# A change to a kernel

A Trainium2 kernel in Tile. Each change is traced through the code before it is run; then its result is given, and at the end why.

## The reference

~~~python
import jax, jax.numpy as jnp
from jax import lax
import numpy as np
D_MODEL = 2048
BATCH = 1
SEQ = 256
DEPTH = 1
CHUNK = 64
Q_BLOCK = 128
N_BRANCH = 3
D_RNN = D_MODEL // 2
N_RNN_BLOCKS = 8
RNN_BLOCK = D_RNN // N_RNN_BLOCKS
CONV_WIDTH = 4
LRU_C = 8.0
N_HEADS = 8
HEAD_DIM = 128
D_ATTN = N_HEADS * HEAD_DIM
D_POOL = D_MODEL // 2
POOL_WINDOWS = (2, 4, 8, 16)
N_POOL_GROUPS = 4
POOL_GROUP = D_POOL // N_POOL_GROUPS
D_FF = ((-(-8 * D_MODEL // 3) + 255) // 256) * 256
NORM_EPS = 1e-6
IN_SIZES = (D_RNN, D_RNN, D_ATTN, D_ATTN, D_ATTN, N_HEADS, D_POOL, N_BRANCH * D_MODEL)
D_IN = D_RNN * 2 + D_ATTN * 3 + N_HEADS + D_POOL + N_BRANCH * D_MODEL
kernel_name = "hybrid_rglru_fox_pool_block"
def rms_norm(x, g):
    xf = x.astype(jnp.float32)
    y = xf * lax.rsqrt(jnp.mean(xf * xf, axis=-1, keepdims=True) + NORM_EPS)
    return (y * g.astype(jnp.float32)).astype(x.dtype)
def split_columns(p):
    offsets = []
    acc = 0
    for s in IN_SIZES[:-1]:
        acc += s
        offsets.append(acc)
    return jnp.split(p, offsets, axis=-1)
def causal_depthwise_conv(u, w, b):
    S = u.shape[1]
    up = jnp.pad(u, ((0, 0), (CONV_WIDTH - 1, 0), (0, 0)))
    out = b + up[:, 0:S] * w[0]
    for k in range(1, CONV_WIDTH):
        out = out + up[:, k:k + S] * w[k]
    return out
def rg_lru(u, w_r, b_r, w_i, b_i, lam):
    B, S, _ = u.shape
    ub = u.reshape(B, S, N_RNN_BLOCKS, RNN_BLOCK)
    r = jax.nn.sigmoid(jnp.einsum('bsnc,ncd->bsnd', ub, w_r).reshape(B, S, D_RNN) + b_r)
    i = jax.nn.sigmoid(jnp.einsum('bsnc,ncd->bsnd', ub, w_i).reshape(B, S, D_RNN) + b_i)
    log_a = (LRU_C * r.astype(jnp.float32)) * jax.nn.log_sigmoid(lam.astype(jnp.float32))
    a = jnp.exp(log_a)
    b_in = jnp.sqrt(-jnp.expm1(2.0 * log_a)) * (i * u).astype(jnp.float32)
    def combine(left, right):
        a1, b1 = left
        a2, b2 = right
        return a1 * a2, a2 * b1 + b2
    _, h = lax.associative_scan(combine, (a, b_in), axis=1)
    return h.astype(u.dtype)
def forgetting_attention(q, k, v, f_logit):
    B, S, H, Dh = q.shape
    nb = S // Q_BLOCK
    scale = Dh ** -0.5
    F = jnp.cumsum(jax.nn.log_sigmoid(f_logit.astype(jnp.float32)), axis=1).transpose(0, 2, 1)
    k_h = k.transpose(0, 2, 1, 3)
    v_h = v.transpose(0, 2, 1, 3)
    q_blocks = q.reshape(B, nb, Q_BLOCK, H, Dh).transpose(1, 0, 3, 2, 4)
    F_blocks = F.reshape(B, H, nb, Q_BLOCK).transpose(2, 0, 1, 3)
    k_pos = jnp.arange(S)
    def one_block(args):
        qb, Fq, blk = args
        s = jnp.einsum('bhqd,bhkd->bhqk', qb, k_h, preferred_element_type=jnp.float32) * scale
        s = s + Fq[..., None] - F[:, :, None, :]
        q_pos = blk * Q_BLOCK + jnp.arange(Q_BLOCK)
        s = jnp.where(q_pos[:, None] >= k_pos[None, :], s, -jnp.inf)
        p = jax.nn.softmax(s, axis=-1)
        return jnp.einsum('bhqk,bhkd->bhqd', p.astype(v_h.dtype), v_h)
    o = lax.map(one_block, (q_blocks, F_blocks, jnp.arange(nb)))
    return o.transpose(1, 0, 3, 2, 4).reshape(B, S, H * Dh)
def multiscale_pool(u, w_pool, scale):
    B, S, _ = u.shape
    uf = u.astype(jnp.float32).reshape(B, S, N_POOL_GROUPS, POOL_GROUP)
    cs = jnp.cumsum(uf, axis=1)
    t = jnp.arange(1, S + 1, dtype=jnp.float32)
    outs = []
    for g, w in enumerate(POOL_WINDOWS):
        c = cs[:, :, g]
        lagged = jnp.pad(c, ((0, 0), (w, 0), (0, 0)))[:, :S]
        cnt = jnp.minimum(t, w)[None, :, None]
        outs.append((c - lagged) / cnt - uf[:, :, g])
    pooled = jnp.stack(outs, axis=2).astype(u.dtype)
    y = jnp.einsum('bsgc,gcd->bsgd', pooled, w_pool).reshape(B, S, D_POOL)
    return y * scale
def hybrid_layer(x, g_mix, w_in, b_forget, conv_w, conv_b, w_rg, b_rg, w_ig, b_ig, lru_lambda,
                 w_pool, pool_scale, w_branch_rnn, w_branch_attn, w_branch_pool, w_out,
                 g_ffn, w_ffn_in, w_ffn_out):
    B, S, _ = x.shape
    h = rms_norm(x, g_mix)
    rnn_x, rnn_y, q, k, v, f_logit, pool_in, gate_logits = split_columns(h @ w_in)
    u = causal_depthwise_conv(rnn_x, conv_w, conv_b)
    y_a = jax.nn.gelu(rnn_y) * rg_lru(u, w_rg, b_rg, w_ig, b_ig, lru_lambda)
    y_b = forgetting_attention(q.reshape(B, S, N_HEADS, HEAD_DIM),
                               k.reshape(B, S, N_HEADS, HEAD_DIM),
                               v.reshape(B, S, N_HEADS, HEAD_DIM),
                               f_logit + b_forget)
    y_c = multiscale_pool(pool_in, w_pool, pool_scale)
    gates = jax.nn.sigmoid(gate_logits.astype(jnp.float32)).astype(x.dtype).reshape(B, S, N_BRANCH, D_MODEL)
    merged = (gates[:, :, 0] * (y_a @ w_branch_rnn)
              + gates[:, :, 1] * (y_b @ w_branch_attn)
              + gates[:, :, 2] * (y_c @ w_branch_pool))
    x = x + merged @ w_out
    h2 = rms_norm(x, g_ffn)
    gate, up = jnp.split(h2 @ w_ffn_in, 2, axis=-1)
    return x + (jax.nn.silu(gate) * up) @ w_ffn_out
def setup_inputs(seed: int = 0) -> dict:
    key = jax.random.key(seed)
    ks = jax.random.split(key, 24)
    f32 = jnp.float32
    nrm = lambda k, shape, s: jax.random.normal(k, shape, f32) * s
    a8 = jax.random.uniform(ks[10], (DEPTH, D_RNN), f32, 0.9, 0.999)
    a = a8 ** (1.0 / LRU_C)
    lru_lambda = jnp.log(a) - jnp.log1p(-a)
    return {
        "x": jax.random.normal(ks[0], (BATCH, SEQ, D_MODEL), f32),
        "g_mix": 1.0 + nrm(ks[1], (DEPTH, D_MODEL), 0.05),
        "w_in": nrm(ks[2], (DEPTH, D_MODEL, D_IN), D_MODEL ** -0.5),
        "b_forget": jax.random.uniform(ks[3], (DEPTH, N_HEADS), f32, 1.0, 4.0),
        "conv_w": nrm(ks[4], (DEPTH, CONV_WIDTH, D_RNN), CONV_WIDTH ** -0.5),
        "conv_b": nrm(ks[5], (DEPTH, D_RNN), 0.02),
        "w_rg": nrm(ks[6], (DEPTH, N_RNN_BLOCKS, RNN_BLOCK, RNN_BLOCK), RNN_BLOCK ** -0.5),
        "b_rg": nrm(ks[7], (DEPTH, D_RNN), 0.02),
        "w_ig": nrm(ks[8], (DEPTH, N_RNN_BLOCKS, RNN_BLOCK, RNN_BLOCK), RNN_BLOCK ** -0.5),
        "b_ig": nrm(ks[9], (DEPTH, D_RNN), 0.02),
        "lru_lambda": lru_lambda,
        "w_pool": nrm(ks[11], (DEPTH, N_POOL_GROUPS, POOL_GROUP, POOL_GROUP), POOL_GROUP ** -0.5),
        "pool_scale": 1.0 + nrm(ks[12], (DEPTH, D_POOL), 0.1),
        "w_branch_rnn": nrm(ks[13], (DEPTH, D_RNN, D_MODEL), D_RNN ** -0.5),
        "w_branch_attn": nrm(ks[14], (DEPTH, D_ATTN, D_MODEL), D_ATTN ** -0.5),
        "w_branch_pool": nrm(ks[15], (DEPTH, D_POOL, D_MODEL), D_POOL ** -0.5),
        "w_out": nrm(ks[16], (DEPTH, D_MODEL, D_MODEL), D_MODEL ** -0.5),
        "g_ffn": 1.0 + nrm(ks[17], (DEPTH, D_MODEL), 0.05),
        "w_ffn_in": nrm(ks[18], (DEPTH, D_MODEL, 2 * D_FF), D_MODEL ** -0.5),
        "w_ffn_out": nrm(ks[19], (DEPTH, D_FF, D_MODEL), D_FF ** -0.5),
        "g_final": 1.0 + nrm(ks[20], (D_MODEL,), 0.05),
    }
def reference(x, g_mix, w_in, b_forget, conv_w, conv_b, w_rg, b_rg, w_ig, b_ig, lru_lambda,
              w_pool, pool_scale, w_branch_rnn, w_branch_attn, w_branch_pool, w_out,
              g_ffn, w_ffn_in, w_ffn_out, g_final):
    for l in range(DEPTH):
        x = hybrid_layer(x, g_mix[l], w_in[l], b_forget[l], conv_w[l], conv_b[l], w_rg[l], b_rg[l],
                         w_ig[l], b_ig[l], lru_lambda[l], w_pool[l], pool_scale[l],
                         w_branch_rnn[l], w_branch_attn[l], w_branch_pool[l], w_out[l],
                         g_ffn[l], w_ffn_in[l], w_ffn_out[l])
    return rms_norm(x, g_final)
_drawn_inputs = setup_inputs
def setup_inputs(seed=0):
    import zlib
    import numpy as np
    out = dict(_drawn_inputs(seed))
    spreads = {}
    factors = {'b_rg': 63.911, 'b_ig': 40.289}
    for name, (base, spread) in spreads.items():
        noise = np.random.default_rng([zlib.crc32(name.encode()), seed]).standard_normal(out[name].shape)
        drawn = base * np.exp(spread * noise) if base else spread * noise
        out[name] = __import__('jax').numpy.asarray(drawn.astype(out[name].dtype))
    for name, factor in factors.items():
        out[name] = (out[name] * factor).astype(out[name].dtype)
    return out
~~~

## The kernel

This version passes the check below. Lines that stand in the diff are not repeated here, as marked.

~~~python
from contextlib import ExitStack
import concourse.bass as bass
import concourse.tile as tile
from concourse import mybir
from concourse._compat import with_exitstack
F32 = mybir.dt.float32
F32R = mybir.dt.float32r
AF = mybir.ActivationFunctionType
ALU = mybir.AluOpType
AX = mybir.AxisListType
P = 128
T = 256
D = 2048
KD = D // P
DB = 1024
KB = DB // P
H = 8
FF = 5632
NF = FF // P
EPS = 1e-6
WIN = (2, 4, 8, 16)
PADW = 16
# ... lines 23 to 28 stand in the diff
def block_kernel(ctx: ExitStack, tc: tile.TileContext, xT, vec,
                 wvf, wqk, wxy, wpi, wgate, wri, wpool, wbr, wout, wffi, wffo, out):
    nc = tc.nc
    V, S, G, PE = nc.vector, nc.scalar, nc.gpsimd, nc.tensor
    const = ctx.enter_context(tc.tile_pool(name="const", bufs=1))
    raw_p = ctx.enter_context(tc.tile_pool(name="raw", bufs=3))
    hl_p = ctx.enter_context(tc.tile_pool(name="hl", bufs=4))
    acc_p = ctx.enter_context(tc.tile_pool(name="acc", bufs=4, space=bass.MemoryType.PSUM))
    aux_p = ctx.enter_context(tc.tile_pool(name="aux", bufs=4, space=bass.MemoryType.PSUM))
    hT_p = ctx.enter_context(tc.tile_pool(name="hT", bufs=1))
    sm = ctx.enter_context(tc.tile_pool(name="sm", bufs=2))
    def acc():
        return acc_p.tile([P, 512], F32, name="acc")
    def aux(dt=F32):
        return aux_p.tile([P, 512], dt, name="aux")
    def load(src, n):
        r = raw_p.tile([P, RAW], F32, name="raw")
        nc.sync.dma_start(r[:, :n], src)
        return r
# ... lines 48 to 55 stand in the diff
        return [split(r, i * n, n) for i in range(parts)]
    def mm_t(ps, hi, lo, rhs, nk, first, last):
        for k in range(nk):
            w = slice(k * P, (k + 1) * P)
# ... lines 60 to 120 stand in the diff
    def log_sigmoid(dst, z, n, nm):
        ab = const.tile([P, n], F32, name=nm + "ab")
        w = const.tile([P, n], F32, name=nm + "w")
        a = const.tile([P, n], F32, name=nm + "a")
        V.scalar_tensor_tensor(ab, z, -1.0, z, ALU.mult, ALU.max)
        S.activation(ab, ab, AF.Exp, scale=-1.0)
        V.tensor_scalar_add(w, ab, 2.0)
        V.reciprocal(w, w)
        V.tensor_mul(ab, ab, w)
        V.tensor_mul(w, ab, ab)
        V.tensor_scalar_mul(a, w, 1.0 / 17.0)
        for c in (15, 13, 11, 9, 7, 5, 3):
            V.scalar_tensor_tensor(a, a, 1.0 / c, w, ALU.add, ALU.mult)
# ... lines 134 to 182 stand in the diff
    G.affine_select(out=ident_f, in_=ident_f, compare_op=ALU.not_equal, fill=1.0, base=0,
                    pattern=[[-1, P]], channel_multiplier=1)
    G.tensor_copy(ident, ident_f)
    mask = at_p.tile([P, 3 * P], F32, name="mask", bufs=1)
    G.memset(mask, 0.0)
    for c in (0, 2):
        G.affine_select(out=mask[:, c * P:(c + 1) * P], in_=mask[:, c * P:(c + 1) * P],
                        compare_op=ALU.is_ge, fill=MASKED, base=0, pattern=[[-1, P]],
                        channel_multiplier=1)
    tri = at_p.tile([P, 2, T], F32, name="tri", bufs=1)
    G.memset(tri, 1.0)
# ... lines 194 to 211 stand in the diff
        return hl
    off = (0, P)
    def scores(h, q, k):
        sc = aux()
        for t in range(2):
            n = (t + 1) * P
            o = sc[:, off[t]:off[t] + n]
            tq = slice(t * P, (t + 1) * P)
            tl = slice(T + t * P, T + (t + 1) * P)
# ... lines 221 to 228 stand in the diff
        pl = at_p.tile([P, 3 * P], F32R, name="pl")
        for t in range(2):
            c = slice(off[t], off[t] + (t + 1) * P)
            V.tensor_tensor_reduce(out=ns[:, c], in0=sc[:, c], in1=mask[:, c], scale=-1.0,
                                   scalar=3e38, op0=ALU.add, op1=ALU.min, accum_out=st[:, t:t + 1])
            S.activation(ns[:, c], ns[:, c], AF.Exp, bias=st[:, t:t + 1], scale=-1.0,
                         accum_out=st[:, 2 + t:3 + t])
        V.reciprocal(st[:, 4:6], st[:, 2:4])
        for t in range(2):
            c = slice(off[t], off[t] + (t + 1) * P)
            S.activation(ph[:, c], ns[:, c], AF.Copy, scale=st[:, 4 + t:5 + t])
            V.scalar_tensor_tensor(pl[:, c], ns[:, c], st[:, 4 + t:5 + t], ph[:, c].bitcast(F32),
                                   ALU.mult, ALU.subtract)
        return ph, pl
    def transposed(ph, pl):
        pT = []
        for nm, src in (("pTh", ph), ("pTl", pl)):
            tp = aux(F32R)
            for d in range(3):
                PE.transpose(tp[:, d * P:(d + 1) * P], src[:, d * P:(d + 1) * P], ident)
            dst = at_p.tile([P, 3 * P], F32R, name=nm)
            if nm == "pTh":
                S.copy(dst, tp[:, :3 * P].bitcast(F32))
            else:
                V.tensor_copy(dst, tp[:, :3 * P].bitcast(F32))
            pT.append(dst)
        return pT
    def values(h, pT):
        po = aux()
        hc = slice(h * P, (h + 1) * P)
        for t in range(2):
            o = po[:, t * P:T]
            c = slice(2 * t * P, (2 * t + 2 - t) * P)
            PE.matmul(o, lhsT=vhl[:, t, 0, hc], rhs=pT[0][:, c], start=t == 0, stop=False)
            PE.matmul(o, lhsT=vhl[:, t, 0, hc], rhs=pT[1][:, c], start=False, stop=False)
# ... lines 264 to 285 stand in the diff
        if prev is not None:
            values(h - 1, prev)
        p = scores(h, q, k)
        nk = qk_proj(h + 1, 1) if h + 1 < H else None
        prev = transposed(*p)
        q, k = nq, nk
    values(H - 1, prev)
    at_p.release()
    yAC_p = tc.alloc_tile_pool(name="yAC", bufs=1)
    yA = yAC_p.tile([P, KB, 2 * T], F32R, name="yA")
    yC = yAC_p.tile([P, KB, 2 * T], F32R, name="yC")
    sg_p = tc.alloc_tile_pool(name="sig", bufs=9)
    mx_p = tc.alloc_tile_pool(name="mix", bufs=1)
    def lru_in(g):
        px = mx_p.tile([P, 2, PADW + T], F32, name="px")
        py = mx_p.tile([P, 2, T], F32, name="py")
        G.memset(px[:, :, :PADW], 0.0)
        for s, dst in ((0, px[:, :, PADW:]), (1, py)):
# ... lines 304 to 316 stand in the diff
                                               ALU.mult, ALU.add)
                uh = mx_p.tile([P, 2, T], F32R, name="uh")
                ul = mx_p.tile([P, 2, T], F32R, name="ul")
# ... lines 320 to 327 stand in the diff
        return u, uh, ul, ga
    def lru_out(g, u, uh, ul, ga):
        rg = mx_p.tile([P, 2, PADW + T], F32, name="rg")[:, :, :T]
        ig = mx_p.tile([P, 2, PADW + T], F32, name="ig")[:, :, :T]
        (hi, lo), = pieces(wri[g], 512, 1)
        for b in range(2):
            n = 2 * g + b
            ps = aux()
            for s in range(2):
                o = ps[:, s * T:(s + 1) * T]
                w = slice((2 * s + b) * P, (2 * s + b + 1) * P)
                PE.matmul(o, lhsT=hi[:, w], rhs=uh[:, b, :], start=True, stop=False)
                PE.matmul(o, lhsT=hi[:, w], rhs=ul[:, b, :], start=False, stop=False)
# ... lines 341 to 355 stand in the diff
        V.tensor_mul(rc, rc, ig)
        for b in range(2):
            V.tensor_tensor_scan(rg[:, b, :], av[:, b, :], rc[:, b, :], 0.0, ALU.mult, ALU.add)
        V.scalar_tensor_tensor(rg, rg, 0.5, ga, ALU.mult, ALU.mult)
        cs = slice(2 * g, 2 * g + 2)
        S.copy(yA[:, cs, :T], rg)
        V.tensor_sub(yA[:, cs, T:], rg, yA[:, cs, :T].bitcast(F32))
    inv = const.tile([P, 4, PADW], F32, name="inv")
    for g, w in enumerate(WIN):
        G.memset(inv[:, g, :], 1.0 / w)
        for t in range(w - 1):
            G.memset(inv[:, g, t:t + 1], 1.0 / (t + 1))
    def pool_in(g):
        w = WIN[g]
        pin = mx_p.tile([P, 2, PADW + T], F32, name="pin")
        G.memset(pin[:, :, :PADW], 0.0)
# ... lines 372 to 378 stand in the diff
            G.tensor_add(nxt[:, :, first:], cur[:, :, first:], cur[:, :, first - sh:PADW + T - sh])
            cur, sh = nxt, sh * 2
            first += sh
        for b in range(2):
            G.tensor_mul(cur[:, b, PADW:2 * PADW], cur[:, b, PADW:2 * PADW], inv[:, g, :])
        V.tensor_sub(cur[:, :, PADW:2 * PADW], cur[:, :, PADW:2 * PADW], pin[:, :, PADW:2 * PADW])
        V.scalar_tensor_tensor(cur[:, :, 2 * PADW:], cur[:, :, 2 * PADW:], 1.0 / w,
                               pin[:, :, 2 * PADW:], ALU.mult, ALU.subtract)
        mh = mx_p.tile([P, 2, T], F32R, name="uh")
        ml = mx_p.tile([P, 2, T], F32R, name="ul")
        S.copy(mh, cur[:, :, PADW:])
        V.tensor_sub(ml, cur[:, :, PADW:], mh.bitcast(F32))
        return mh, ml
    def pool_out(g, mh, ml):
        (hi, lo), = pieces(wpool[g], 512, 1)
        ps = aux()
        for d in range(2):
            o = ps[:, d * T:(d + 1) * T]
            for c in range(2):
                w_ = slice(c * T + d * P, c * T + (d + 1) * P)
                PE.matmul(o, lhsT=hi[:, w_], rhs=mh[:, c, :], start=c == 0, stop=False)
                PE.matmul(o, lhsT=hi[:, w_], rhs=ml[:, c, :], start=False, stop=False)
                PE.matmul(o, lhsT=lo[:, w_], rhs=mh[:, c, :], start=False, stop=c == 1)
        for d in range(2):
            n = 2 * g + d
            o = ps[:, d * T:(d + 1) * T]
            sc_ = vecs[:, PS + n:PS + n + 1]
# ... lines 406 to 411 stand in the diff
        if g:
            pool_out(g - 1, *pool)
# ... lines 414 to 437 stand in the diff
        for b, y in enumerate((yB, yC, yA)):
            hi, lo = split(r3, b * 1024, 1024) if b < 2 else split(r1, 0, 1024)
            ps = acc()
# ... lines 441 to 453 stand in the diff
            S.square(sacc, xt[:, 0, :])
        else:
# ... lines 456 to 479 stand in the diff
    yB_p.release()
    ac_p = tc.alloc_tile_pool(name="act", bufs=1)
    act = ac_p.tile([P, NF, 2 * T], F32R, name="act")
# ... lines 483 to 488 stand in the diff
        V.tensor_mul(gt, gt, R2)
        S.activation(gt, gt, AF.Silu)
        evac_t(pu, up)
        G.tensor_mul(up, up, R2)
        V.tensor_mul(gt, gt, up)
# ... lines 494 to 499 stand in the diff
            n = min(16, NF - a)
            r = load(wffo[m, :, a * P:(a + n) * P], n * P)
            for c in range(0, n, 8):
# ... lines 503 to 519 stand in the diff
    return w.reshape(k, P, n, P).transpose(2, 1, 0, 3).reshape(n, P, k * P)
def kernel(**inputs):
    import numpy as np
    import concourse.bacc as _bacc
    from concourse.bass_utils import run_bass_kernel_spmd as _run
    a = {k: np.asarray(v) for k, v in inputs.items()}
    x = a["x"].reshape(T, D)
    w = a["w_in"].reshape(D, -1)
    def cols(name):
        return a[name].reshape(-1, P).T
    def pair(p, q):
        s = np.stack([p, q], axis=1)
        return s.reshape(-1, *s.shape[2:])
    vec = np.concatenate([
        cols("g_mix"), cols("g_ffn"), cols("conv_w"), cols("conv_b"), cols("b_rg"), cols("b_ig"),
        cols("lru_lambda"), cols("pool_scale"),
        np.broadcast_to(a["b_forget"].reshape(1, H), (P, H)), cols("g_final")], axis=1)
    V0, F0, G0 = 4 * DB, 5 * DB, 6 * DB + H
    wvf = w[:, V0:F0 + H].reshape(8, 2, P, 3 * VB).transpose(0, 2, 1, 3).reshape(8, P, RAW)
    sec = [_blocks(w[:, i * DB:(i + 1) * DB], KD) for i in range(4)]
    gate = [_blocks(w[:, G0 + i * D:G0 + (i + 1) * D], KD) for i in range(3)]
    rg = np.stack([a["w_rg"].reshape(8, P, P), a["w_ig"].reshape(8, P, P)])
    up = _blocks(a["w_ffn_in"].reshape(D, 2 * FF), KD)
    lay = {
        "xT": x.T.reshape(KD, P, T).transpose(1, 0, 2),
        "vec": vec,
        "wvf": wvf,
        "wqk": pair(sec[2], sec[3]),
        "wxy": pair(sec[0], sec[1]),
        "wpi": _blocks(w[:, F0 + H:G0], KD),
        "wgate": np.stack([gate[1], gate[2], gate[0]], axis=1).reshape(-1, P, D),
        "wri": rg.reshape(2, 4, 2, P, P).transpose(1, 3, 0, 2, 4).reshape(4, P, 512),
        "wpool": a["w_pool"].reshape(4, 2, P, T).transpose(0, 2, 1, 3).reshape(4, P, 512),
        "wbr": np.concatenate([_blocks(a[f"w_branch_{n}"].reshape(DB, D), KB)
                               for n in ("attn", "pool", "rnn")], axis=2),
        "wout": _blocks(a["w_out"].reshape(D, D), KD),
        "wffi": pair(up[:NF], up[NF:]),
        "wffo": _blocks(a["w_ffn_out"].reshape(FF, D), NF),
    }
    nc = _bacc.Bacc("TRN2", target_bir_lowering=False, num_devices=1)
    arrays, args = {}, []
    for name, v in lay.items():
        v = np.ascontiguousarray(v)
        arrays[f"in_{name}"] = v
        args.append(nc.dram_tensor(f"in_{name}", v.shape, mybir.dt.from_np(v.dtype),
                                   kind="ExternalInput").ap())
    args.append(nc.dram_tensor("out_0", (P, KD, T), F32, kind="ExternalOutput").ap())
    with tile.TileContext(nc) as tc:
        block_kernel(tc, *args)
    r = _run(nc, [arrays], core_ids=[0])
    got = r.results[0]["out_0"]
    return np.ascontiguousarray(got.transpose(2, 1, 0).reshape(1, T, D))
~~~

## The check

Each version is built for the chip and then run in the instruction-level simulator with its race detector on. The run must end, and the outputs must be finite and agree with the reference within bounds. A version can fail by a data race, a semaphore race, a deadlock, NaN or inf, wrong values, a read of memory that it has not written, or a refusal by the build. The simulator fills memory that was never written with NaN and refuses most reads of bytes that still belong to an earlier tile. Tile gives a tile its slot at its first write; tiles of one tag take their slots in the order in which the code first writes them, while other ready work may be reordered; a deadlock over slots is found when the kernel is built.

## Change 1, to the kernel above

~~~diff
--- before.py
+++ after.py
@@ -23,6 +23,10 @@
 VB = 344
 RAW = 2 * 3 * VB
 MASKED = -1e30
+KNORM = 6
+GATES = (2, 2, 2, 4)
+WARM = 8
+AHEAD = 200
 GM, GF, CW, CB, BR, BI, LM, PS, BF, GL = 0, 16, 32, 64, 72, 80, 88, 96, 104, 112
 NV = 128
 @with_exitstack
@@ -48,8 +52,9 @@
     def split(r, a, n):
         hi = hl_p.tile([P, RAW // 2], F32R, name="whi")
         lo = hl_p.tile([P, RAW // 2], F32R, name="wlo")
-        S.copy(hi[:, :n], r[:, a:a + n])
-        V.tensor_sub(lo[:, :n], r[:, a:a + n], hi[:, :n].bitcast(F32))
+        with tc.high_priority(offset=AHEAD):
+            S.copy(hi[:, :n], r[:, a:a + n])
+            V.tensor_sub(lo[:, :n], r[:, a:a + n], hi[:, :n].bitcast(F32))
         return hi, lo
     def pieces(src, n, parts):
         r = load(src, parts * n)
@@ -60,61 +65,69 @@
             PE.matmul(ps, lhsT=hi[:, w], rhs=rhs(k), start=first and k == 0, stop=False)
             PE.matmul(ps[:, :T], lhsT=lo[:, w], rhs=rhs(k)[:, :T], start=False,
                       stop=last and k == nk - 1)
-    def evac_t(ps, dst):
+    def mm_n(ps, hi, lo, rhs, nk, first, last):
+        for k in range(nk):
+            w = slice(k * P, (k + 1) * P)
+            o = ps[:, :T]
+            PE.matmul(o, lhsT=hi[:, w], rhs=rhs(k)[:, :T], start=first and k == 0, stop=False)
+            PE.matmul(o, lhsT=hi[:, w], rhs=rhs(k)[:, T:], start=False, stop=False)
+            PE.matmul(o, lhsT=lo[:, w], rhs=rhs(k)[:, :T], start=False, stop=last and k == nk - 1)
+    def evac_t(ps, dst, scale=1.0):
         tmp = sm.tile([P, T], F32, name="evt")
-        S.copy(tmp, ps[:, T:])
-        V.tensor_add(dst, ps[:, :T], tmp)
-    def proj_t(src, rhs):
-        ps = acc()
+        with tc.high_priority(offset=AHEAD):
+            if scale == 1.0:
+                S.copy(tmp, ps[:, T:])
+                V.tensor_add(dst, ps[:, :T], tmp)
+            else:
+                S.activation(tmp, ps[:, T:], AF.Copy, scale=scale)
+                V.scalar_tensor_tensor(dst, ps[:, :T], scale, tmp, ALU.mult, ALU.add)
+    def proj_t(src, rhs, bank=None):
+        ps = acc() if bank is None else bank
         for i, (hi, lo) in enumerate(pieces(src, 1024, 2)):
             mm_t(ps, hi, lo, lambda k, i=i: rhs(i * 8 + k), 8, i == 0, i == 1)
         return ps
     hT = hT_p.tile([P, KD, 2 * T], F32R, name="hT")
     vecs = const.tile([P, NV], F32, name="vecs")
-    Rq = const.tile([P, T], F32, name="Rq")
     x_p = ctx.enter_context(tc.tile_pool(name="x", bufs=1))
     xt = x_p.tile([P, KD, T], F32, name="xt")
     yB_p = tc.alloc_tile_pool(name="yB", bufs=1)
     yB = yB_p.tile([P, KB, 2 * T], F32R, name="yB")
+    at_p = tc.alloc_tile_pool(name="attn", bufs=2)
+    vhl = at_p.tile([P, 2, 2, DB], F32R, name="vhl", bufs=1)
     st_p = tc.alloc_tile_pool(name="start", bufs=1)
-    S.dma_start(vecs, vec)
+    nc.sync.dma_start(vecs, vec)
     ones = const.tile([P, P], F32, name="ones")
     G.memset(ones, 1.0)
-    part = st_p.tile([P, 2, T], F32, name="part")
-    wv = {}
-    def load_v(k):
-        wv[k] = raw_p.tile([P, RAW], F32, name="raw")
-        for c in range(2):
-            nc.sync.dma_start(wv[k][:, c * RAW // 2:(c + 1) * RAW // 2],
-                              wvf[k // 2, :, c * RAW // 2:(c + 1) * RAW // 2])
-    for k in range(0, KD, 2):
-        ks = slice(k, k + 2)
-        S.dma_start(xt[:, ks, :], xT[:, ks, :])
-        if k < 6:
-            load_v(k)
-        xg = st_p.tile([P, 2, T], F32, name="xg", bufs=2)
-        for c in range(2):
-            V.tensor_scalar_mul(xg[:, c, :], xt[:, k + c, :], vecs[:, GM + k + c:GM + k + c + 1])
-        S.copy(hT[:, ks, :T], xg)
-        V.tensor_sub(hT[:, ks, T:], xg, hT[:, ks, :T].bitcast(F32))
-        if k == 0:
-            G.tensor_mul(part, xt[:, ks, :], xt[:, ks, :])
-        else:
-            sq = st_p.tile([P, 2, T], F32, name="sq", bufs=2)
-            G.tensor_mul(sq, xt[:, ks, :], xt[:, ks, :])
+    part = st_p.tile([P, T], F32, name="part")
+    warm = aux()
+    for _ in range(WARM):
+        PE.matmul(warm[:, :P], lhsT=ones, rhs=ones, start=True, stop=True)
+    def prepare_x(k):
+        g_ = vecs[:, GM + k:GM + k + 1]
+        with tc.high_priority(offset=AHEAD):
+            S.activation(hT[:, k, :T], xt[:, k, :], AF.Copy, scale=g_)
+            V.scalar_tensor_tensor(hT[:, k, T:], xt[:, k, :], g_, hT[:, k, :T].bitcast(F32),
+                                   ALU.mult, ALU.subtract)
+        sq = part
+        if k:
+            sq = st_p.tile([P, T], F32, name="sq", bufs=2)
+        S.square(sq, xt[:, k, :])
+        if k:
             G.tensor_add(part, part, sq)
-    ssum = st_p.tile([P, T], F32, name="ssum")
-    G.tensor_add(ssum, part[:, 0, :], part[:, 1, :])
     def rsqrt_mean(dst, ss, n, pool, nm):
         ms = pool.tile([P, n], F32, name=nm[0])
         rt = pool.tile([P, n], F32, name=nm[1])
         r0 = pool.tile([P, n], F32, name="nr", bufs=1)
-        V.tensor_scalar(ms, ss, 1.0 / D, EPS, ALU.mult, ALU.add)
+        for i, part in enumerate(ss):
+            w = n // len(ss)
+            V.tensor_scalar(ms[:, i * w:(i + 1) * w], part, 1.0 / D, EPS, ALU.mult, ALU.add)
         S.sqrt(rt, ms)
         V.reciprocal(r0, rt)
         V.tensor_mul(rt, r0, r0)
         V.tensor_mul(rt, rt, ms)
         V.tensor_scalar(rt, rt, -0.5, 1.5, ALU.mult, ALU.add)
+        if dst is None:
+            return r0, rt
         V.tensor_mul(dst, r0, rt)
     def rhs_h(k):
         return hT[:, k, :]
@@ -134,49 +147,6 @@
         V.scalar_tensor_tensor(a, a, 1.0, ab, ALU.add, ALU.mult)
         V.tensor_scalar_min(w, z, 0.0)
         V.scalar_tensor_tensor(dst, a, -2.0, w, ALU.mult, ALU.add)
-    ps = [[(acc if j < 2 else aux)() for _ in range(2)] for j in range(3)]
-    for k in range(0, KD, 2):
-        if k not in wv:
-            load_v(k)
-        r = wv.pop(k)
-        for c in range(2):
-            hi, lo = split(r, c * RAW // 2, RAW // 2)
-            for j in range(3):
-                w = slice(j * VB, (j + 1) * VB)
-                for t in range(2):
-                    xh = hT[:, k + c, t * P:(t + 1) * P]
-                    xl = hT[:, k + c, T + t * P:T + (t + 1) * P]
-                    o = ps[j][t][:, :VB]
-                    PE.matmul(o, lhsT=xh, rhs=hi[:, w], start=k + c == 0, stop=False)
-                    PE.matmul(o, lhsT=xh, rhs=lo[:, w], start=False, stop=False)
-                    PE.matmul(o, lhsT=xl, rhs=hi[:, w], start=False, stop=k + c == KD - 1)
-    pss = aux()
-    PE.matmul(pss[:, :T], lhsT=ones, rhs=ssum, start=True, stop=True)
-    for t in range(2):
-        PE.matmul(pss[:, T + t:T + t + 1], lhsT=ssum[:, t * P:(t + 1) * P], rhs=ones[:, :1],
-                  start=True, stop=True)
-    Rall = const.tile([P, T + 2], F32, name="Rall")
-    rsqrt_mean(Rall, pss[:, :T + 2], T + 2, st_p, ("r1ms", "r1rt"))
-    Rrow = Rall[:, :T]
-    rcol = Rall[:, T:]
-    V.tensor_scalar_mul(Rq, Rrow, float(P) ** -0.5)
-    st_p.release()
-    s2 = const.tile([P, KB], F32, name="s2")
-    log_sigmoid(s2, vecs[:, LM:LM + KB], KB, "lm")
-    V.tensor_scalar_mul(s2, s2, -4.0)
-    at_p = tc.alloc_tile_pool(name="attn", bufs=2)
-    vhl = at_p.tile([P, 2, 2, DB], F32R, name="vhl", bufs=1)
-    fl = const.tile([P, 2, H], F32, name="fl")
-    for j in range(3):
-        n = VB if j < 2 else DB - 2 * VB
-        for t in range(2):
-            cs = slice(j * VB, j * VB + n)
-            S.activation(vhl[:, t, 0, cs], ps[j][t][:, :n], AF.Copy, scale=rcol[:, t:t + 1])
-            V.scalar_tensor_tensor(vhl[:, t, 1, cs], ps[j][t][:, :n], rcol[:, t:t + 1],
-                                   vhl[:, t, 0, cs].bitcast(F32), ALU.mult, ALU.subtract)
-            if j == 2:
-                V.scalar_tensor_tensor(fl[:, t, :], ps[j][t][:, n:n + H], rcol[:, t:t + 1],
-                                       vecs[:, BF:BF + H], ALU.mult, ALU.add)
     ident_f = at_p.tile([P, P], F32, name="ident_f", bufs=1)
     ident = const.tile([P, P], F32R, name="ident")
     G.memset(ident_f, 0.0)
@@ -194,18 +164,86 @@
     for t in range(2):
         G.affine_select(out=tri[:, t, :], in_=tri[:, t, :], compare_op=ALU.is_ge, fill=0.0,
                         base=-t * P, pattern=[[1, T]], channel_multiplier=-1)
-    sel = at_p.tile([P, H, T], F32R, name="sel", bufs=1)
-    nsel = at_p.tile([P, H, P], F32R, name="nsel", bufs=1)
-    for o, v in ((sel, 1.0), (nsel, -1.0)):
+    LF = at_p.tile([P, H, T], F32R, name="LF", bufs=1)
+    RF = at_p.tile([P, H, T], F32R, name="RF", bufs=1)
+    for o, v, first in ((LF, -1.0, 64), (RF, 1.0, 0)):
         G.memset(o.bitcast(F32), 0.0)
-        for base in (0, -32):
+        for base in (-first, -first - 32):
             G.affine_select(out=o, in_=o, compare_op=ALU.not_equal, fill=v, base=base,
-                            pattern=[[-1, H], [0, o.shape[2]]], channel_multiplier=1)
-    def qk_proj(h, s):
-        ps = proj_t(wqk[2 * h + s], rhs_h)
+                            pattern=[[-1, H], [0, T]], channel_multiplier=1)
+    ps = [[(acc if j < 2 else aux)() for _ in range(2)] for j in range(3)]
+    rcol = const.tile([P, 2], F32, name="rcol")
+    def stats():
+        pss = aux()
+        PE.matmul(pss[:, :T], lhsT=ones, rhs=part, start=True, stop=True)
+        for t in range(2):
+            PE.matmul(pss[:, T + t:T + t + 1], lhsT=part[:, t * P:(t + 1) * P], rhs=ones[:, :1],
+                      start=True, stop=True)
+        Rall = st_p.tile([P, T + 2], F32, name="Rall")
+        rsqrt_mean(Rall, [pss[:, :T + 2]], T + 2, st_p, ("r1ms", "r1rt"))
+        G.tensor_copy(rcol, Rall[:, T:])
+        return Rall[:, :T]
+    def normalise(k):
+        g_ = vecs[:, GM + k:GM + k + 1]
+        xn = st_p.tile([P, T], F32, name="xn", bufs=2)
+        G.tensor_mul(xn, xt[:, k, :], Rrow)
+        S.activation(hT[:, k, :T], xn, AF.Copy, scale=g_)
+        V.scalar_tensor_tensor(hT[:, k, T:], xn, g_, hT[:, k, :T].bitcast(F32), ALU.mult, ALU.subtract)
+    W3 = 3 * VB
+    loaded = normal = 0
+    for k in range(0, KD, 2):
+        r = raw_p.tile([P, RAW], F32, name="raw")
+        for c in range(2):
+            ahead = k + c if k < 2 else min(KD - 1, 2 * k + c)
+            new = range(loaded, ahead + 1)
+            for kx in new:
+                nc.sync.dma_start(xt[:, kx, :], xT[:, kx, :])
+            loaded = max(loaded, ahead + 1)
+            step = W3 if k + c else VB
+            for a in range(c * W3, (c + 1) * W3, step):
+                nc.sync.dma_start(r[:, a:a + step], wvf[k // 2, :, a:a + step])
+            for kx in new:
+                prepare_x(kx)
+        if k == KNORM:
+            Rrow = stats()
+        for c in range(2):
+            step = W3 if k + c else VB
+            for a in range(0, W3, step):
+                hi, lo = split(r, c * W3 + a, step)
+                for j in range(a // VB, (a + step) // VB):
+                    w = slice(j * VB - a, (j + 1) * VB - a)
+                    for t in range(2):
+                        xh = hT[:, k + c, t * P:(t + 1) * P]
+                        xl = hT[:, k + c, T + t * P:T + (t + 1) * P]
+                        o = ps[j][t][:, :VB]
+                        PE.matmul(o, lhsT=xh, rhs=hi[:, w], start=k + c == 0, stop=False)
+                        PE.matmul(o, lhsT=xh, rhs=lo[:, w], start=False, stop=False)
+                        PE.matmul(o, lhsT=xl, rhs=hi[:, w], start=False, stop=k + c == KD - 1)
+        if k >= KNORM:
+            for kx in range(normal, min(normal + 4, k + 2) if k < KD - 2 else KD):
+                normalise(kx)
+                normal = kx + 1
+    psq = proj_t(wqk[0], rhs_h, aux())
+    st_p.release()
+    s2 = const.tile([P, KB], F32, name="s2")
+    log_sigmoid(s2, vecs[:, LM:LM + KB], KB, "lm")
+    V.tensor_scalar_mul(s2, s2, -4.0)
+    fl = const.tile([P, 2, H], F32, name="fl")
+    for j in range(3):
+        n = VB if j < 2 else DB - 2 * VB
+        for t in range(2):
+            cs = slice(j * VB, j * VB + n)
+            S.activation(vhl[:, t, 0, cs], ps[j][t][:, :n], AF.Copy, scale=rcol[:, t:t + 1])
+            V.scalar_tensor_tensor(vhl[:, t, 1, cs], ps[j][t][:, :n], rcol[:, t:t + 1],
+                                   vhl[:, t, 0, cs].bitcast(F32), ALU.mult, ALU.subtract)
+            if j == 2:
+                V.scalar_tensor_tensor(fl[:, t, :], ps[j][t][:, n:n + H], rcol[:, t:t + 1],
+                                       vecs[:, BF:BF + H], ALU.mult, ALU.add)
+    def qk_proj(h, s, ps=None):
+        if ps is None:
+            ps = proj_t(wqk[2 * h + s], rhs_h)
         a = at_p.tile([P, T], F32, name="qka")
-        evac_t(ps, a)
-        V.tensor_mul(a, a, Rrow if s else Rq)
+        evac_t(ps, a, 1.0 if s else float(P) ** -0.5)
         hl = at_p.tile([P, 2 * T], F32R, name=f"qk{s}")
         S.copy(hl[:, :T], a)
         V.tensor_sub(hl[:, T:], a, hl[:, :T].bitcast(F32))
@@ -221,8 +259,7 @@
             PE.matmul(o, lhsT=q[:, tq], rhs=k[:, :n], start=True, stop=False)
             PE.matmul(o, lhsT=q[:, tq], rhs=k[:, T:T + n], start=False, stop=False)
             PE.matmul(o, lhsT=q[:, tl], rhs=k[:, :n], start=False, stop=False)
-            PE.matmul(o, lhsT=FT[:, tq], rhs=sel[:, h, :n], start=False, stop=False)
-            PE.matmul(o, lhsT=nsel[:, h, :], rhs=FT[:, :n], start=False, stop=True)
+            PE.matmul(o, lhsT=LF[:, h, tq], rhs=RF[:, h, :n], start=False, stop=True)
         ns = at_p.tile([P, 3 * P], F32, name="ns")
         st = at_p.tile([P, 8], F32, name="st")
         ph = at_p.tile([P, 3 * P], F32R, name="ph")
@@ -264,22 +301,22 @@
             PE.matmul(o, lhsT=vhl[:, t, 1, hc], rhs=pT[0][:, c], start=False, stop=t == 1)
         S.copy(yB[:, h, :T], po[:, :T])
         V.tensor_sub(yB[:, h, T:], po[:, :T], yB[:, h, :T].bitcast(F32))
-    q, k = qk_proj(0, 0), qk_proj(0, 1)
+    q, k = qk_proj(0, 0, psq), qk_proj(0, 1)
     ls = at_p.tile([P, 2, P], F32, name="ls", bufs=1)
     G.memset(ls, 0.0)
     lsv = const.tile([P, 2, H], F32, name="lsv")
     log_sigmoid(lsv.rearrange("p a b -> p (a b)"), fl.rearrange("p a b -> p (a b)"), 2 * H, "fg")
-    V.tensor_copy(ls[:, :, 0:H], lsv)
-    V.tensor_copy(ls[:, :, 32:32 + H], lsv)
+    for c in range(0, P, 32):
+        G.tensor_copy(ls[:, :, c:c + H], lsv)
     psf = aux()
     for t in range(2):
         PE.matmul(psf[:, :T], lhsT=ls[:, t, :], rhs=tri[:, t, :], start=t == 0, stop=t == 1)
-    FT = at_p.tile([P, T], F32R, name="FT", bufs=1)
-    G.memset(FT.bitcast(F32), 0.0)
-    FTt = at_p.tile([P, T], F32R, name="FTt", bufs=1)
-    S.copy(FT[0:H, :], psf[0:H, :T])
-    S.copy(FTt[32:32 + H, :], psf[32:32 + H, :T])
-    V.tensor_sub(FT[32:32 + H, :], psf[32:32 + H, :T], FTt[32:32 + H, :].bitcast(F32))
+    FT = at_p.tile([P, 1, T], F32R, name="FT", bufs=1)
+    S.copy(FT[:, 0, :], psf[:, :T])
+    for c in (32, 96):
+        V.tensor_sub(FT[c:c + 32, 0, :], psf[c:c + 32, :T], FT[c:c + 32, 0, :].bitcast(F32))
+    S.copy(LF[0:64], FT[0:64].bitcast(F32).broadcast_to([64, H, T]))
+    S.copy(RF[64:P], FT[64:P].bitcast(F32).broadcast_to([64, H, T]))
     prev = None
     for h in range(H):
         nq = qk_proj(h + 1, 0) if h + 1 < H else None
@@ -304,13 +341,13 @@
             for b in range(2):
                 ps = proj_t(wxy[2 * (2 * g + b) + s], rhs_h)
                 evac_t(ps, dst[:, b, :])
-                V.tensor_mul(dst[:, b, :], dst[:, b, :], Rrow)
             if s == 0:
                 u = mx_p.tile([P, 2, T], F32, name="u")
                 for b in range(2):
                     n = 2 * g + b
-                    V.tensor_scalar(u[:, b, :], px[:, b, PADW:], vecs[:, CW + 24 + n:CW + 25 + n],
-                                    vecs[:, CB + n:CB + n + 1], ALU.mult, ALU.add)
+                    S.activation(u[:, b, :], px[:, b, PADW:], AF.Identity,
+                                 scale=vecs[:, CW + 24 + n:CW + 25 + n],
+                                 bias=vecs[:, CB + n:CB + n + 1])
                     for w in range(3):
                         V.scalar_tensor_tensor(u[:, b, :], px[:, b, PADW - 3 + w:PADW - 3 + w + T],
                                                vecs[:, CW + w * 8 + n:CW + w * 8 + n + 1], u[:, b, :],
@@ -320,8 +357,8 @@
                 S.copy(uh, u)
                 V.tensor_sub(ul, u, uh.bitcast(F32))
         ga = mx_p.tile([P, 2, T], F32, name="ga")
-        G.tensor_mul(ga, py, py)
-        G.tensor_scalar(ga, ga, 0.044715, 1.0, ALU.mult, ALU.add)
+        S.square(ga, py)
+        S.activation(ga, ga, AF.Copy, scale=0.044715, bias=1.0)
         G.tensor_mul(ga, ga, py)
         S.activation(ga, ga, AF.Tanh, scale=0.7978845608028654)
         V.scalar_tensor_tensor(ga, ga, 1.0, py, ALU.add, ALU.mult)
@@ -341,15 +378,15 @@
                 PE.matmul(o, lhsT=lo[:, w], rhs=uh[:, b, :], start=False, stop=True)
             S.activation(rg[:, b, :], ps[:, :T], AF.Sigmoid, bias=vecs[:, BR + n:BR + n + 1])
             S.activation(ig[:, b, :], ps[:, T:], AF.Sigmoid, bias=vecs[:, BI + n:BI + n + 1])
+        rc = mx_p.tile([P, 2, T], F32, name="rc")
+        av = mx_p.tile([P, 2, T], F32, name="av")
         for b in range(2):
             n = 2 * g + b
             S.activation(rg[:, b, :], rg[:, b, :], AF.Tanh, scale=s2[:, n:n + 1])
-        rc = mx_p.tile([P, 2, T], F32, name="rc")
-        av = mx_p.tile([P, 2, T], F32, name="av")
-        V.tensor_scalar_add(rc, rg, 1.0)
-        V.reciprocal(rc, rc)
+            S.activation(rc[:, b, :], rg[:, b, :], AF.Copy, bias=1.0)
+            V.reciprocal(rc[:, b, :], rc[:, b, :])
         V.scalar_tensor_tensor(rg, rg, 2.0, rc, ALU.mult, ALU.mult)
-        V.tensor_scalar(av, rg, -1.0, 1.0, ALU.mult, ALU.add)
+        S.activation(av, rg, AF.Copy, scale=-1.0, bias=1.0)
         V.scalar_tensor_tensor(rc, av, 1.0, rg, ALU.add, ALU.mult)
         S.sqrt(rc, rc)
         G.tensor_mul(ig, ig, u)
@@ -372,7 +409,6 @@
         for b in range(2):
             ps = proj_t(wpi[2 * g + b], rhs_h)
             evac_t(ps, pin[:, b, PADW:])
-            V.tensor_mul(pin[:, b, PADW:], pin[:, b, PADW:], Rrow)
         cur, sh, first = pin, 1, 1
         while sh < w:
             nxt = mx_p.tile([P, 2, PADW + T], F32, name="lev0" if sh in (1, 4) else "lev1")
@@ -406,6 +442,13 @@
             S.activation(yC[:, n, :T], o, AF.Copy, scale=sc_)
             V.scalar_tensor_tensor(yC[:, n, T:], o, sc_, yC[:, n, :T].bitcast(F32), ALU.mult,
                                    ALU.subtract)
+    def gate(n):
+        ps = proj_t(wgate[n], rhs_h)
+        a = sg_p.tile([P, T], F32, name="sig")
+        evac_t(ps, a)
+        S.activation(a, a, AF.Sigmoid)
+        sigs[n] = a
+    sigs = {}
     lru = pool = None
     for g in range(4):
         got = lru_in(g)
@@ -414,24 +457,14 @@
         lru = got
         pool = pool_in(g)
         lru_out(g, *lru)
-    def gates(m):
-        got = []
-        for b in range(3):
-            ps = proj_t(wgate[3 * m + b], rhs_h)
-            a = sg_p.tile([P, T], F32, name="sig")
-            evac_t(ps, a)
-            G.tensor_mul(a, a, Rrow)
-            S.activation(a, a, AF.Sigmoid)
-            got.append(a)
-        return got
-    ahead = {0: gates(0)}
-    pool_out(3, *pool)
-    ahead[1] = gates(1)
+        for i in range(GATES[g]):
+            gate(len(sigs))
+            if g == 3 and i == 1:
+                pool_out(3, *pool)
     mx_p.release()
     mT_p = tc.alloc_tile_pool(name="mT", bufs=1)
     mT = mT_p.tile([P, KD, 2 * T], F32R, name="mT")
     for m in range(KD):
-        sg = ahead.pop(m)
         r3 = load(wbr[m, :, 0:2048], 2048)
         r1 = load(wbr[m, :, 2048:3072], 1024)
         tot = sm.tile([P, T], F32, name="t0")
@@ -441,13 +474,16 @@
             mm_t(ps, hi, lo, lambda k, y=y: y[:, k, :], KB, True, True)
             o = tot if b == 0 else sm.tile([P, T], F32, name="t1")
             evac_t(ps, o)
-            V.tensor_mul(o, o, sg[b])
-            if b:
-                G.tensor_add(tot, tot, o)
-        S.copy(mT[:, m, :T], tot)
-        V.tensor_sub(mT[:, m, T:], tot, mT[:, m, :T].bitcast(F32))
-        if m + 2 < KD:
-            ahead[m + 2] = gates(m + 2)
+            with tc.high_priority(offset=AHEAD):
+                V.tensor_mul(o, o, sigs[3 * m + b])
+                if b:
+                    (G if b == 1 else V).tensor_add(tot, tot, o)
+        with tc.high_priority(offset=AHEAD):
+            S.copy(mT[:, m, :T], tot)
+            V.tensor_sub(mT[:, m, T:], tot, mT[:, m, :T].bitcast(F32))
+        for _ in range(3):
+            if len(sigs) < 3 * KD:
+                gate(len(sigs))
     h2 = hT_p.tile([P, KD, 2 * T], F32R, name="hT")
     def squares(m, sacc):
         if m == 0:
@@ -456,24 +492,18 @@
             sq = sm.tile([P, T], F32, name="t1")
             S.square(sq, xt[:, m, :])
             G.tensor_add(sacc, sacc, sq)
-    def row_rstd(sacc, nm):
-        ps = aux()
-        PE.matmul(ps[:, :T], lhsT=ones, rhs=sacc, start=True, stop=True)
-        R = Rq if nm == "n2" else Rall[:, :T]
-        rsqrt_mean(R, ps[:, :T], T, sm, ("t0", "t1"))
-        return R
     s2acc = const.tile([P, T], F32, name="sacc")
     for m in range(KD):
         ps = proj_t(wout[m], lambda k: mT[:, k, :])
         o = sm.tile([P, T], F32, name="t0")
         evac_t(ps, o)
-        V.tensor_add(xt[:, m, :], xt[:, m, :], o)
         g_ = vecs[:, GF + m:GF + m + 1]
-        S.activation(h2[:, m, :T], xt[:, m, :], AF.Copy, scale=g_)
-        V.scalar_tensor_tensor(h2[:, m, T:], xt[:, m, :], g_, h2[:, m, :T].bitcast(F32), ALU.mult,
-                               ALU.subtract)
+        with tc.high_priority(offset=AHEAD):
+            V.tensor_add(xt[:, m, :], xt[:, m, :], o)
+            S.activation(h2[:, m, :T], xt[:, m, :], AF.Copy, scale=g_)
+            V.scalar_tensor_tensor(h2[:, m, T:], xt[:, m, :], g_, h2[:, m, :T].bitcast(F32),
+                                   ALU.mult, ALU.subtract)
         squares(m, s2acc)
-    R2 = row_rstd(s2acc, "n2")
     mT_p.release()
     sg_p.release()
     yAC_p.release()
@@ -483,6 +513,11 @@
     for f in range(NF):
         pg = proj_t(wffi[2 * f], lambda k: h2[:, k, :])
         pu = proj_t(wffi[2 * f + 1], lambda k: h2[:, k, :])
+        if f == 0:
+            ps = aux()
+            PE.matmul(ps[:, :T], lhsT=ones, rhs=s2acc, start=True, stop=True)
+            R2 = const.tile([P, T], F32, name="R2")
+            rsqrt_mean(R2, [ps[:, :T]], T, sm, ("t0", "t1"))
         gt = sm.tile([P, T], F32, name="t0")
         up = sm.tile([P, T], F32, name="t1")
         evac_t(pg, gt)
@@ -494,6 +529,8 @@
         S.copy(act[:, f, :T], gt)
         V.tensor_sub(act[:, f, T:], gt, act[:, f, :T].bitcast(F32))
     s3acc = const.tile([P, T], F32, name="sacc")
+    rcol3 = const.tile([P, 2], F32, name="rcol3")
+    last = KD - 1
     for m in range(KD):
         ps = acc()
         for a in range(0, NF, 16):
@@ -503,17 +540,43 @@
                 nk = min(8, n - c)
                 hi, lo = split(r, c * P, nk * P)
                 k0 = a + c
-                mm_t(ps, hi, lo, lambda k, k0=k0: act[:, k0 + k, :], nk, k0 == 0, k0 + nk == NF)
-        o = sm.tile([P, T], F32, name="t0")
-        evac_t(ps, o)
-        V.tensor_add(xt[:, m, :], xt[:, m, :], o)
-        squares(m, s3acc)
-        S.activation(xt[:, m, :], xt[:, m, :], AF.Copy, scale=vecs[:, GL + m:GL + m + 1])
-    R3 = row_rstd(s3acc, "n3")
+                if m == last and k0 == 32:
+                    pss = [aux()[:, :1] for _ in range(2)]
+                    for t in range(2):
+                        PE.matmul(pss[t], lhsT=s3acc[:, t * P:(t + 1) * P], rhs=ones[:, :1],
+                                  start=True, stop=False)
+                (mm_n if m == last else mm_t)(ps, hi, lo, lambda k, k0=k0: act[:, k0 + k, :], nk,
+                                              k0 == 0, k0 + nk == NF)
+        g_ = vecs[:, GL + m:GL + m + 1]
+        if m < last:
+            o = sm.tile([P, T], F32, name="t0")
+            evac_t(ps, o)
+            V.tensor_add(xt[:, m, :], xt[:, m, :], o)
+            squares(m, s3acc)
+            S.activation(xt[:, m, :], xt[:, m, :], AF.Copy, scale=g_)
+            if m == last // 2:
+                S.sqrt(rcol3, s3acc[:, :2])
+        else:
+            V.tensor_add(xt[:, m, :], xt[:, m, :], ps[:, :T])
+            sq = sm.tile([P, T], F32, name="t1")
+            S.square(sq, xt[:, m, :])
+            S.activation(xt[:, m, :], xt[:, m, :], AF.Copy, scale=g_)
+    for t in range(2):
+        tq = slice(t * P, (t + 1) * P)
+        PE.matmul(pss[t], lhsT=sq[:, tq], rhs=ones[:, :1], start=False, stop=True)
+    f0, f1 = rsqrt_mean(None, pss, 2, const, ("r3ms", "r3rt"))
+    diag = sm.tile([P, T], F32, name="t0")
+    R3 = aux()
+    for t in range(2):
+        tq = slice(t * P, (t + 1) * P)
+        V.tensor_scalar(diag[:, tq], ident.bitcast(F32), f0[:, t:t + 1], f1[:, t:t + 1], ALU.mult,
+                        ALU.mult)
+        PE.matmul(R3[:, tq], lhsT=ones, rhs=diag[:, tq], start=True, stop=True)
     for m in range(KD):
-        (V if m % 3 != 2 else G).tensor_mul(xt[:, m, :], xt[:, m, :], R3)
-        if m % 4 == 3:
-            nc.sync.dma_start(out[:, m - 3:m + 1, :], xt[:, m - 3:m + 1, :])
+        V.tensor_mul(xt[:, m, :], xt[:, m, :], R3[:, :T])
+        first = {0: 0, last: last}.get(m, m - 1)
+        if m % 2 == 0 or m == last:
+            (nc.sync if m % 4 else S).dma_start(out[:, first:m + 1, :], xt[:, first:m + 1, :])
     ac_p.release()
 def _blocks(w, k):
     n = w.shape[1] // P
~~~

### Trace

**Step 1. Hunks in order.**
- Constants `KNORM = 6`, `GATES = (2, 2, 2, 4)`, `WARM`, `AHEAD`.
- `split` and `evac_t` gain priority; `evac_t` gains `scale`; `proj_t` gains `bank`; `mm_n` is new.
- Start: `part` is now [P, T]; `warm` takes an `aux` bank; `prepare_x` writes `hT` and adds into `part`; `at_p` and `vhl` move ahead of `st_p`; `rsqrt_mean` takes a list.
- The V projection moves below the masks. `sel`/`nsel` become `LF`/`RF`. `stats` and `normalise` are new and `hT` is normalised in place, so later multiplications by `Rrow` and `Rq` go.
- Scores: one decay matmul replaces two; `FT` gets four row groups.
- LRU: several V and G operations move to S.
- Gates: dictionary `sigs` over tag `sig` (9 slots); ten gates precede the merge loop.
- `R2` moves into the FFN at `f == 0`; the last output block uses `mm_n`, two `aux` banks for `pss`, and `diag`/`R3`.
- Output DMAs alternate between the sync and scalar queues.

**Step 2. PSUM at the start.** `warm` takes aux 1, `ps[2][0]` and `ps[2][1]` take aux 2 and 3, `pss` in `stats` takes aux 4. `psq` is the fifth aux tile and needs a released slot: `warm` has only its eight writes, so its slot returns. The four `acc` slots hold `ps[0]` and `ps[1]`. The next `acc` tile comes from `qk_proj(0, 1)`, and the `vhl` evacuations are written before that call. No cycle here.

**Step 3. Loading loop by hand.** The line is `ahead = k + c if k < 2 else min(KD - 1, 2 * k + c)`.
- k=0: ahead 0, then 1. Chunks 0 and 1 are loaded and prepared; `loaded` = 2.
- k=2: ahead 4, then 5. Chunks 2, 3, 4, then 5.
- k=4: ahead 8, then 9. Chunks 6 to 9.
- k=6: ahead 12, then 13. Chunks 10 to 13; `loaded` = 14.
- k=8: ahead min(15, 16) = 15. Chunks 14 and 15.

Every `hT[:, k + c]` used by the V matmuls has been prepared by then, as at k=6 chunks 6 and 7. That closes the read of `hT`. The accumulation into `part` runs on the same schedule, and needs its own step.

**Step 4. Is `part` complete when `stats` reads it?** `if k == KNORM: Rrow = stats()` is written at k=6, after `prepare_x(13)`. The adds into `part` written so far are chunks 0 to 13. The matmul `PE.matmul(pss[:, :T], lhsT=ones, rhs=part, ...)` therefore reads 14 of 16 chunks, 1792 channels of 2048. The adds `G.tensor_add(part, part, sq)` for k=14 and 15 are written in trip k=8. Tile tracks these as writes after the read, so they cannot come into `pss`.

Does anything correct the sum? `rsqrt_mean` scales by `1.0 / D` with D = 2048, and `stats` is called only once. `Rrow` is used for all sixteen `normalise` calls, and `rcol` for `vhl` and `fl`. Nothing adds the missing chunks. With x from a normal distribution, the mean square comes out near 0.875 of its value, so the reciprocal root is near sqrt(16/14) = 1.069. Every normalised row is about 7% too large, with a small variation per row.

**Step 5. Does the 7% reach the output?** q and k both carry it, so the scores grow by about 14%. v, the pool input, both LRU inputs, the gate logits and the forget logits each carry 7%. The branch outputs enter `merged`, which is added to `xt` before the second norm. The final normalisation cannot remove an error in the branch relative to the residual. All values are finite. The kernel splits operands into hi and lo parts, which points to a comparison much finer than percent.

**Step 6. `normalise` order.** k=6: chunks 0 to 3; k=8: 4 to 7; k=10: 8 to 11; k=12: min(16, 14), so 12 and 13; k=14: 14 and 15. Each follows the V matmul of its chunk in the code, and Tile orders the write of `hT` after those reads. `psq` is projected after chunk 15. `Rrow` lies in `st_p`, and its last reader comes before `st_p.release()`. All chunks are covered once.

**Step 7. `LF`/`RF`.** `LF` has -1 at rows 64+h and 96+h, `RF` has 1 at rows h and 32+h. `FT` rows 0 to 31 and 64 to 95 are hi; the subtractions at 32 and 96 make lo. `LF[0:64]` times `RF` gives +F of the query, `LF[64:]` times `RF[64:P]` gives -F of the key. `ls` is zeroed, so the other rows are zero, not unwritten. The algebra matches the two removed matmuls.

**Step 8. Can the tenth `sig` tile block the kernel?** Ten gates are written before the merge loop, with nine slots. Gate 9 needs gate 0's slot, whose reader is the `V.tensor_mul(o, o, sigs[3 * m + b])` of m=0, b=0. While gate 9 waits it holds one of four `acc` slots and one of two `evt` slots. The merge's first product needs one `acc`, one `evt` and `t0`, which remain, and its V work is ready and may go first. Gate 12 meets gate 3 at m=1 in the same way. No closed cycle appears in tags `acc`, `evt` or `sig`; a small doubt stays about scheduling.

**Step 9. Tail.** `pss` opens two separate aux banks with `start=True`, using `s3acc` over m = 0 to 14, and closes them with `sq` of m=15, so sixteen chunks are counted there. `R3` takes a third aux bank. `diag` holds `ident` scaled by `f0` and `f1`, and ones times it broadcasts the factor along columns. Only V reads `R3`, as GpSimd must not touch PSUM per the Trainium skill's PSUM page. `sqrt(rcol3)` reads written, nonnegative data and has no consumer.

**Step 10. Space and operands.** During the start `at_p` (near 57 KiB) and `st_p` (near 9 KiB) coexist with `hT` 32, `xt` 16, `yB` 16, `hl` 32, `raw` 24 and about 11 for `sm` and `const`. That is near 198 KiB of about 208, so there is room. The V subtraction for rows 32 and 96 has one PSUM and one SBUF input, which is legal.

**Step 11. Weighing.** The incomplete sum in Step 4 is certain on every schedule: `part` lacks chunks 14 and 15 at the only `stats` call. The slot doubt of Step 8 is merely possible and looks resolved. The forecast is a run to the end with finite values that differ from the reference by percents.

Verdict before the run: it gives wrong values (chance of passing: 4 in 100).

### Result

The version gave wrong values.

~~~text
output 0 (1, 256, 2048): relative error 5.500e-02 (under 2e-2 is asked for); farthest at (0, 120, 598): -1.9491021633148193 for -1.6735644340515137
~~~

## Trying a fix

Step 4 found it: `KNORM = 6` calls `stats` with 14 of 16 chunks in `part`, about 7% too much scale. The relative error 5.500e-02 against 2e-2 fits that. `KNORM = 8` puts the call after `prepare_x(15)`, keeping the in-place normalisation.

~~~diff
--- before.py
+++ after.py
@@ -24,5 +24,5 @@
 RAW = 2 * 3 * VB
 MASKED = -1e30
-KNORM = 6
+KNORM = 8
 GATES = (2, 2, 2, 4)
 WARM = 8
~~~

At k=8 all sixteen squares are in `part` before `stats` reads it. `normalise` then covers chunks 0 to 3, 4 to 7, 8 to 11 and, at k=14, 12 to 15, each after its V matmuls and once only. No tile or bank is added. The remaining risk is a second numerical fault that the 5.500e-02 hid, such as in the decay matmul or the tail, and Steps 7 and 9 found none. Chance of passing: 94 in 100.

The patched version passed the check.

The pass confirms the cause, and the patch cures it: `part` is whole when `stats` reads it (not run on a chip). It gives up the statistics and the first normalisation in trip k=6, so trips 8 to 14 take four chunks each. Another place to mend is `ahead`, with a line that reaches chunk 15 by k=6, at the price of earlier loads. No run tested the other hunks alone.

## Why change 1 failed

The deciding rule comes from the code: a mean over `D` needs every chunk added before its sum is read, since Tile keeps the order in which the code writes conflicting accesses. Before the change, `ssum` was formed after the loop over all chunks. A chip would compute the same wrong arithmetic (not run).

The trace in hindsight. The forecast was right, and Step 4 decided it. Step 10 is false in "`at_p` (near 57 KiB)": single tiles give 38 KiB and doubled ones 25 KiB, so 63, and the total is near 204 KiB instead of "near 198 KiB". It still fits. Step 5's guess of a comparison "much finer than percent" is false: the bound is 2e-2.

The failing run already settles that the build finds space and no slot deadlock, which closes Step 8's doubt for that version. The patched version has the same `GATES` and nine `sig` slots, and it passed.

To carry over. When a reduction moves from after a loading loop into one of its trips, count which chunks have been added by the trip that reads the sum, and compare with the divisor.
